# A change to a kernel

A Trainium2 kernel in raw Bass for eight cores. Each change is traced through the code before it is run; then its result is given, and at the end why.

## The inputs

From the reference program:

~~~python
D_MODEL = 1024
BATCH = 8
SEQ = 2048
DEPTH = 1
DEC_BATCH = 128
DEC_SEQ = 1
PAST_LEN = 16384
D_MIX = 2 * D_MODEL
SSD_WIDTH = (3 * D_MIX) // 4
SSD_HEAD_DIM = 64
SSD_HEADS = SSD_WIDTH // SSD_HEAD_DIM
SSD_GROUPS = 4
SSD_HEADS_PER_GROUP = SSD_HEADS // SSD_GROUPS
SSD_STATE = 64
SSD_CONV_W = 4
SSD_CHUNK = 128
CONV_DIM = SSD_WIDTH + 2 * SSD_GROUPS * SSD_STATE
POOL_WIDTH = D_MIX - SSD_WIDTH
POOL_WINDOWS = (2, 4, 8, 16)
POOL_GROUPS = len(POOL_WINDOWS)
POOL_GROUP_DIM = POOL_WIDTH // POOL_GROUPS
POOL_MAX = max(POOL_WINDOWS)
D_FF = 128 * ((8 * D_MODEL // 3 + 127) // 128)
FFN_CONV_W = 3
IN_COLS = SSD_WIDTH + CONV_DIM + SSD_HEADS + POOL_WIDTH
EPS = 1e-6
def setup_inputs(seed: int = 0) -> dict:
    key = jax.random.key(seed)
    ks = jax.random.split(key, 24)
    f32 = jnp.float32
    L = DEPTH
    def nrm(k, shape, scale):
        return jax.random.normal(k, shape, f32) * scale
    dt0 = jnp.exp(jax.random.uniform(ks[10], (L, SSD_HEADS), f32, math.log(1e-3), math.log(1e-1)))
    return {
        "x_prompt": nrm(ks[0], (BATCH, SEQ, D_MODEL), 1.0),
        "x_sample": nrm(ks[1], (DEC_BATCH, DEC_SEQ, D_MODEL), 1.0),
        "state_ssm": nrm(ks[2], (L, DEC_BATCH, SSD_HEADS, SSD_HEAD_DIM, SSD_STATE), 0.1),
        "state_conv": nrm(ks[3], (L, DEC_BATCH, SSD_CONV_W - 1, CONV_DIM), 1.0),
        "state_pool": nrm(ks[4], (L, DEC_BATCH, POOL_MAX - 1, POOL_WIDTH), 1.0),
        "state_ffn_conv": nrm(ks[5], (L, DEC_BATCH, FFN_CONV_W - 1, 2 * D_FF), 1.0),
        "norm1_w": 1.0 + nrm(ks[6], (L, D_MODEL), 0.02),
        "w_in": nrm(ks[7], (L, D_MODEL, IN_COLS), D_MODEL ** -0.5),
        "conv_w": nrm(ks[8], (L, SSD_CONV_W, CONV_DIM), SSD_CONV_W ** -0.5),
        "conv_b": nrm(ks[9], (L, CONV_DIM), 0.02),
        "dt_bias": dt0 + jnp.log(-jnp.expm1(-dt0)),
        "a_log": jnp.log(jax.random.uniform(ks[11], (L, SSD_HEADS), f32, 1.0, 16.0)),
        "d_skip": 1.0 + nrm(ks[12], (L, SSD_HEADS), 0.1),
        "ssd_norm_w": 1.0 + nrm(ks[13], (L, SSD_WIDTH), 0.02),
        "pool_w": nrm(ks[14], (L, POOL_GROUPS, POOL_GROUP_DIM, POOL_GROUP_DIM), POOL_GROUP_DIM ** -0.5),
        "pool_scale": 1.0 + nrm(ks[15], (L, POOL_WIDTH), 0.1),
        "w_out": nrm(ks[16], (L, D_MIX, D_MODEL), D_MIX ** -0.5),
        "norm2_w": 1.0 + nrm(ks[17], (L, D_MODEL), 0.02),
        "w_up": nrm(ks[18], (L, D_MODEL, 2 * D_FF), D_MODEL ** -0.5),
        "ffn_conv_w": nrm(ks[19], (L, FFN_CONV_W, 2 * D_FF), FFN_CONV_W ** -0.5),
        "ffn_conv_b": nrm(ks[20], (L, 2 * D_FF), 0.02),
        "w_down": nrm(ks[21], (L, D_FF, D_MODEL), D_FF ** -0.5),
        "final_norm_w": 1.0 + nrm(ks[22], (D_MODEL,), 0.02),
    }
~~~

## The kernel

This version passes the check below. Parts that the changes do not touch are left out, as marked.

~~~python
import contextlib
import numpy as np
import concourse.bass as bass
import concourse.mybir as mybir
from concourse.bass_utils import run_bass_kernel_spmd
F32 = mybir.dt.float32
BF16 = mybir.dt.bfloat16
AF = mybir.ActivationFunctionType
ALU = mybir.AluOpType
AX = mybir.AxisListType
NCORES = 8
D = 1024
SEQ = 2048
NS = 16
H = 24
P = 64
NST = 64
G = 4
SSDW = 1536
CONVD = 2048
POOLW = 512
DFF = 2816
INC = 4120
EPS = 1e-6
# ... lines 25 to 28 left out
NEGBIG = -30000.0
class Signal:
    def __init__(self, nc, stack, name, table, step=1):
        self.sem = stack.enter_context(nc.semaphore(name))
        self.table = table.setdefault(name, {})
        self.step = step
        self.count = 0
    def did(self, *event):
        self.count += self.step
        self.table[event] = self.count
        return self.sem, self.step
    def after(self, *event):
        return self.sem, self.table.get(event, 1)
    def total(self):
        return self.sem, max(self.table.values(), default=1)
def bc(ap, shape):
    return ap.to_broadcast(list(shape))
def build_pass(table):
    nc = bass.Bass("TRN2", target_bir_lowering=False)
    def dram(name, shape, kind, dt=F32):
        return nc.dram_tensor(name, list(shape), dt, kind=kind).ap()
    EI, EO = "ExternalInput", "ExternalOutput"
# ... lines 51 to 90 left out
    def signal(name, step=1):
        return Signal(nc, st, name, table, step)
    def sb(stack, name, shape, dt=F32):
        return stack.enter_context(nc.sbuf_tensor(name, list(shape), dt))
    ps = st.enter_context(nc.psum_tensor("ps", [128, 8, 512], F32))
    ident = sb(st, "ident", [128, 128])
    identb = sb(st, "identb", [128, 128], BF16)
    tri = sb(st, "tri", [128, 128])
    ones = sb(st, "ones", [128, 128])
    negtri = sb(st, "negtri", [128, 128], BF16)
    tri16 = sb(st, "tri16", [128, 128], BF16)
# ... lines 102 to 112 left out
    def cw(k, c):
        return vecA[:, 16 + k * 16 + c:17 + k * 16 + c]
    def cb(c):
        return vecA[:, 80 + c:81 + c]
    def fw(k, c):
        return vecB[:, k * 44 + c:k * 44 + c + 1]
    def fb(c):
        return vecB[:, 132 + c:133 + c]
# ... lines 121 to 156 left out
    ssd_mm = signal("ssd_mm")
    ssd_act = signal("ssd_act")
    ssd_dve = signal("ssd_dve")
    ssd_pool = signal("ssd_pool")
# ... lines 161 to 168 left out
    dt_act = signal("dt_act")
    dt_dve = signal("dt_dve")
# ... lines 171 to 209 left out
    WA = sb(ws, "WA", [128, 8 * INC + 16 * D], BF16)
# ... lines 211 to 250 left out
    PC = 16
    NIT = 3 * (P // PC)
# ... lines 253 to 259 left out
    with nc.Block() as block:
# ... lines 261 to 355 left out
            def rstd(col, n, rows, ev):
                e.activation(col, col, AF.Ln, scale=1.0 / n, bias=eps_t[0:rows, :]).then_inc(*smp_act.did(ev, "ln"))
                e.wait_ge(*smp_act.after(ev, "ln"))
                e.activation(col, col, AF.Exp, scale=-0.5).then_inc(*smp_act.did(ev, "rstd"))
# ... lines 360 to 413 left out
        def _(e):
            e.wait_ge(*const_made.after("tri"))
            e.tensor_copy(identb[:], ident[:]).then_inc(*const_dve.did("identb"))
            e.tensor_copy(tri16[:], tri[:]).then_inc(*const_dve.did("tri16"))
# ... lines 418 to 438 left out
            def bcw(k):
                return bc(cw3[:, k, :].unsqueeze(2), [128, 16, NS])
# ... lines 441 to 472 left out
            e.tensor_tensor(Tb[:, 0, :], B_r[:], C_r[:], ALU.mult).then_inc(*smp_dve.did("bc"))
            e.wait_ge(*smp_dve.after("bc"))
            e.tensor_reduce(cb_r[:], Tb[:, 0, :], AX.X, ALU.add).then_inc(*smp_dve.did("cb_r"))
            for i in range(NIT):
# ... lines 477 to 482 left out
            e.wait_ge(*smp_dve.after("state_y", NIT - 1))
            e.tensor_tensor(y_r[:], y_r[:], bc(dec_r[:].unsqueeze(2), [128, 3, P]), ALU.mult).then_inc(*smp_dve.did("y_dec"))
            e.wait_ge(*smp_dve.after("y_dec"))
            e.scalar_tensor_tensor(y_r[:].rearrange("p s d -> p (s d)"), dtx_r[:].rearrange("p s d -> p (s d)"),
                                   cb_r[:, 0:1], y_r[:].rearrange("p s d -> p (s d)"),
                                   ALU.mult, ALU.add).then_inc(*smp_dve.did("y_r"))
            e.tensor_tensor(dtx_s[:].rearrange("p (h d) -> p h d", h=H),
                            xbc_tok[:, 0:SSDW].rearrange("p (h d) -> p h d", h=H),
                            bc(D_bc[0:NS, :].unsqueeze(2), [NS, H, P]), ALU.mult).then_inc(*smp_dve.did("xD"))
            e.wait_ge(*y_tok_ld.after())
            e.wait_ge(*smp_dve.after("xD"))
# ... lines 494 to 497 left out
            e.tensor_tensor(ycatTs[:, 0:12, :], ps[:, 2, 0:12 * NS].rearrange("p (k t) -> p k t", k=12),
                            bc(ssdw.unsqueeze(2), [128, 12, NS]), ALU.mult).then_inc(*smp_dve.did("ycat"))
            e.wait_ge(*xs_in_ld.after("res"))
            for hh in range(2):
# ... lines 502 to 592 left out
    pst = contextlib.ExitStack()
    xin = sb(pst, "xin", [128, D])
    hnT = [sb(pst, f"hnT{i}", [128, 8, T1], BF16) for i in range(2)]
    Rst = [sb(pst, f"Rst{i}", [128, 3 + T1]) for i in range(4)]
    Acc = [sb(pst, f"Acc{i}", [128, T1]) for i in range(6)]
    xc = [sb(pst, f"xc{i}", [128, 4, T1], BF16) for i in range(2)]
    halo = sb(pst, "halo", [128, 16, 3])
    x_tok = [sb(pst, f"x_tok{i}", [128, 2, SSDW], BF16) for i in range(2)]
    BT16 = sb(pst, "BT16", [128, 2, T1], BF16)
    Cz = [sb(pst, f"Cz{i}", [128, 4, T1], BF16) for i in range(2)]
    Bz = [sb(pst, f"Bz{i}", [128, 2, 4, 128], BF16) for i in range(2)]
    V = sb(pst, "V", [128, 4, 15 + T1])
    SA = [sb(pst, f"SA{g}", [128, 15 + T1]) for g in range(2)]
    SB = [sb(pst, f"SB{g}", [128, 15 + T1]) for g in range(2)]
    mT16 = sb(pst, "mT16", [128, 4, T1], BF16)
    dt_tok = [sb(pst, f"dt_tok{i}", [128, 2 * H]) for i in range(2)]
    lndt = [sb(pst, f"lndt{i}", [128, 2 * H]) for i in range(2)]
    sm = [sb(pst, f"sm{i}", [128, 3, 2 * H]) for i in range(2)]
    nacum = [sb(pst, f"nacum{i}", [128, 2 * H]) for i in range(2)]
    dtA = sb(pst, "dtA", [128, 2 * H])
    dtA16 = [sb(pst, f"dtA16{i}", [128, 2, 2 * H], BF16) for i in range(2)]
    w2 = [sb(pst, f"w2{i}", [128, 2 * H]) for i in range(2)]
    cdecH = [sb(pst, f"cdecH{i}", [128, 2, 12]) for i in range(2)]
    xw = sb(pst, "xw", [128, SSDW], BF16)
    CBsb = sb(pst, "CBsb", [128, 4, 128], BF16)
    EM = [sb(pst, f"EM{i}", [128, 4, 128], BF16) for i in range(4)]
    zy = [sb(pst, f"zy{i}", [128, SSDW]) for i in range(2)]
    y1b = sb(pst, "y1b", [128, SSDW], BF16)
    ss = [sb(pst, f"ss{i}", [128, 5]) for i in range(2)]
    junkB = sb(pst, "junkB", [128, 384], BF16)
    Dmat = sb(pst, "Dmat", [128, H, 128], BF16)
    H32 = sb(pst, "H32", [128, 768])
    H16 = sb(pst, "H16", [128, 768], BF16)
    ycatS = sb(pst, "ycatS", [128, 12, 128], BF16)
    ycatP = sb(pst, "ycatP", [128, 4, T1], BF16)
    xres = sb(pst, "xres", [128, D])
    L = 15 + T1
    NCH = SEQ // 128
    SUMS = []
    WIN = []
    for g in range(4):
        cur, lo = V[:, g, :], 0
# ... lines 635 to 641 left out
    LASTSUM = [0, 2, 5, 9]
    GPOS = (0, 1, 2, 3, 4, 6, 8, 10, 11, 12)
    ZPOS = (5, 7, 9)
    SLOTS = range(-4, NCH + 1)
    def heads(v, n):
        return bc(v.unsqueeze(2), [128, n, P])
    def is_chunk(c):
        return 0 <= c < NCH
    def next_tile(c):
        t = c // 2 + 1
        return t if 0 <= t < NT1 else None
    def proj_place(c, pos):
        n = 13 * (c + 4) + pos
        m = n - 2
        while m >= 0:
            pc, pp = m // 13 - 4, m % 13
            if (pp in ZPOS and is_chunk(pc + 1)) or (pp in GPOS and next_tile(pc) is not None):
                return 4 + n % 2, (pc, pp)
            m -= 2
        return 4 + n % 2, None
    def y_bank(c, b):
        return (3 * c + b) % 2
    def wait(e, sig, *event):
        if event in sig.table:
            e.wait_ge(*sig.after(*event))
    with nc.Block() as block:
# ... lines 668 to 682 left out
        def gate_mm(e, c, b):
            if not is_chunk(c + 1):
                return
            t, j = (c + 1) // 2, (c + 1) % 2
            bank, held = proj_place(c, ZPOS[b])
            if held:
                wait(e, proj_free, *held)
            for kc in range(8):
                m = e.matmul(ps[:, bank, :], hnT[t % 2][:, kc, j * 128:(j + 1) * 128],
                             w_in_sb[:, kc, b * 512:(b + 1) * 512], start=kc == 0, stop=kc == 7)
            m.then_inc(*proj_mm.did(c, ZPOS[b]))
        def decay_mm(e, c, k):
            if not is_chunk(c):
                return
            t, j = c // 2, c % 2
            if k == 0:
                wait(e, dt_dve, t, "lo")
                wait(e, res_dve, c - 2, 1)
            elif k == 1:
                wait(e, res_dve, c - 2, 0)
            else:
                wait(e, ssd_act, c, "E", k - 2)
            for h in range(4 * k, 4 * k + 4):
                A = ps[:, 2 + k % 2, (h % 4) * 128:(h % 4 + 1) * 128]
                hj = j * H + h
                e.matmul(A, bc(dtA16[t % 2][:, 0, hj:hj + 1], [128, 128]), tri16[:], start=True, stop=False)
                e.matmul(A, bc(dtA16[t % 2][:, 1, hj:hj + 1], [128, 128]), tri16[:], start=False, stop=False)
                m = e.matmul(A, identb[:], negtri[:], start=False, stop=True)
            m.then_inc(*ssd_mm.did(c, "decay", k))
        def yoff_mm(e, c, b):
            if not is_chunk(c):
                return
            t, j = c // 2, c % 2
            if b == 0:
                wait(e, ssd_act, c - 1, "H16")
                wait(e, init_pool, "H16")
                wait(e, chan_act, t, 15, 1)
                if j == 0:
                    wait(e, dt_dve, t, "acum")
                else:
                    wait(e, win_act, t, 3)
            elif b == 1:
                wait(e, cb_act, c)
            else:
                wait(e, ssd_dve, c, "y1b", 0)
            col = b * 512
            while col < (b + 1) * 512:
                g = col // 384
                n = min((g + 1) * 384, (b + 1) * 512) - col
                src = (g // 2) * 384 + col - g * 384
                m = e.matmul(ps[:, 6 + b % 2, col - b * 512:col - b * 512 + n],
                             Cz[t % 2][:, g, j * 128:(j + 1) * 128], H16[:, src:src + n])
                col += n
            m.then_inc(*ssd_mm.did(c, "yoff", b))
        def yadd_mm(e, c, b):
            if not is_chunk(c):
                return
            n = 3 * c + b - 2
            wait(e, ssd_dve, c, "y1b", b)
            wait(e, y_dve, n // 3, "gated", n % 3)
            e.matmul(ps[:, y_bank(c, b), :], identb[:], y1b[:, b * 512:(b + 1) * 512], start=True, stop=False,
                     skip_group_check=True).then_inc(*ssd_mm.did(c, "yadd", b))
        def ydiag_mm(e, c, k):
            if not is_chunk(c):
# ... lines 747 to 751 left out
            if j == 0 and k == 0:
                wait(e, chan_act, t, "tok", 2)
            wait(e, ssd_dve, c, "M", k)
            for h in range(4 * k, 4 * k + 4):
                yo = ps[:, y_bank(c, b), h % 8 * 64:(h % 8 + 1) * 64]
                xh = x_tok[t % 2][:, j, h * 64:(h + 1) * 64]
                e.matmul(yo, EM[(6 * c + k) % 4][:, h % 4, :], xh, start=False, stop=False, skip_group_check=True)
                m = e.matmul(yo, Dmat[:, h, :], xh, start=False, stop=h % 8 == 7, skip_group_check=True)
            m.then_inc(*ssd_mm.did(c, "ydiag", k))
        def state_mm(e, c, jj):
            if not is_chunk(c):
                return
            t, j = c // 2, c % 2
            wait(e, ssd_dve, c, "y1b", 2 - jj)
            wait(e, chan_dve, t, "Bz")
            wait(e, ssd_pool, c, "xw")
            for a in range(2):
                g = 2 * jj + a
                m = e.matmul(ps[:, 6 + jj, 0:384], Bz[t % 2][:, j, g, :], xw[:, g * 384:(g + 1) * 384],
                             start=a == 0, stop=a == 1)
            m.then_inc(*ssd_mm.did(c, "state", jj))
        def y_transpose(e, c, b):
            if not is_chunk(c):
# ... lines 775 to 789 left out
        def out_proj(e, c, hh):
            if not is_chunk(c):
                return
            j = c % 2
            if hh == 0:
                wait(e, y_dve, c, "ycat", 2)
                wait(e, win_act, c // 2, 3)
            for kc in range(16):
                lhs = ycatS[:, kc, :] if kc < 12 else ycatP[:, kc - 12, j * 128:(j + 1) * 128]
                m = e.matmul(ps[:, 3 - hh, :], lhs, w_out_sb[:, kc, hh * 512:(hh + 1) * 512], start=kc == 0, stop=kc == 15)
            m.then_inc(*out_mm.did(c, hh))
        def hn_transpose(e, c, half):
# ... lines 802 to 804 left out
            if half == 0:
                wait(e, norm_act, c, "xn")
                wait(e, hn_dve, c - 1, 0)
                wait(e, ssd_dve, s, "state", 0)
                wait(e, chan_act, s // 2 + 1, "tok", 2 * (s % 2))
            else:
                wait(e, hn_dve, c - 1, 1)
                wait(e, ssd_dve, s, "state", 1)
            for i in range(4):
                kc = half * 4 + i
                m = e.transpose(ps[:, 6 + half, i * 128:(i + 1) * 128], xin[:, kc * 128:(kc + 1) * 128], ident[:])
            m.then_inc(*hn_tr.did(c, half))
        def chan_transpose(e, c, q):
# ... lines 818 to 821 left out
            if q % 2 == 0:
                wait(e, ssd_dve, c, "state", 0)
                wait(e, dt_dve, t, "bias") if q else wait(e, dt_dve, t - 1, "acum")
            else:
                wait(e, hn_dve, c + 4, 1)
# ... lines 827 to 832 left out
        def small_mm(e, c):
# ... lines 834 to 844 left out
            else:
                wait(e, chan_act, t, "tok", 2)
                wait(e, dt_dve, t, "dtA")
                e.matmul(ps[:, 6, 0:2 * H], tri[:], dtA[:])
                e.matmul(ps[:, 6, 2 * H:4 * H], ones[:], dtA[:]).then_inc(*dt_mm.did(t, "acum"))
        def pool_proj(e, c, half):
# ... lines 851 to 853 left out
            if half == 0:
                wait(e, win_dve, t)
                wait(e, chan_act, t + 1, "tok", 1)
                wait(e, hn_dve, c + 4, 1)
                wait(e, ssd_dve, c, "state", 1)
            else:
                wait(e, dt_dve, t + 1, "bias")
                wait(e, ssd_dve, c, "state", 0)
            for g in (2 * half, 2 * half + 1):
                m = e.matmul(ps[:, 7 - half, (g % 2) * T1:(g % 2 + 1) * T1], pw16[:, g, :], mT16[:, g, :])
            m.then_inc(*pool_mm.did(t, half))
        def cb_mm(e, c):
            if not is_chunk(c):
                return
            t, j = c // 2, c % 2
            wait(e, chan_act, t, 15, 1)
            wait(e, chan_act, t, 13)
            wait(e, win_act, t, 1) if j else wait(e, chan_dve, t, "Bz")
            wait(e, ssd_dve, c - 1, "state", 1)
            for g in range(4):
                m = e.matmul(ps[:, 7, g * 128:(g + 1) * 128], BT16[:, g // 2, j * 128:(j + 1) * 128],
                             Cz[t % 2][:, g, j * 128:(j + 1) * 128])
            m.then_inc(*cb_mmed.did(c))
        @block.tensor
        def _(e):
# ... lines 879 to 925 left out
            for q in range(4):
                if q < 2:
                    e.wait_ge(*ssd_dve.after(NCH - 1, "state", q))
                else:
                    e.wait_ge(*tail_act.after("conv", q - 2))
# ... lines 931 to 939 left out
            for q in range(6):
                e.wait_ge(*(ssd_dve.after(NCH - 1, "state", 1) if q < 2 else tail_act.after("state", q - 2)))
                e.wait_ge(*y_dve.after(NCH - 1, "gated", 2))
                e.transpose(ps[:, q % 2, 0:128], H32[:, q * 128:(q + 1) * 128], ident[:]).then_inc(*tail_pe.did("state", q))
        def exp_sums(e, c):
            if c % 2 or not is_chunk(c):
                return
            t = c // 2
            s = sm[t % 2][:].rearrange("p a h -> p (a h)")
            wait(e, dt_dve, t, "nacum")
            e.activation(s, s, AF.Exp).then_inc(*ssd_act.did(t, "sm"))
        def decay_exp(e, c, k):
            if not is_chunk(c):
                return
            t, j = c // 2, c % 2
            n = 6 * c + k - 4
            wait(e, ssd_mm, c, "decay", k)
            wait(e, ssd_mm, n // 6, "ydiag", n % 6)
            for h in range(4 * k, 4 * k + 4):
                hj = j * H + h
                m = e.activation(EM[(6 * c + k) % 4][:, h % 4, :], ps[:, 2 + k % 2, (h % 4) * 128:(h % 4 + 1) * 128],
                                 AF.Exp, bias=nacum[t % 2][:, hj:hj + 1], scale=1.0)
            m.then_inc(*ssd_act.did(c, "E", k))
        def group_tap(e, c, i):
            t = next_tile(c)
            if t is None:
                return
            gi, pos = 10 * (c % 2) + i, GPOS[i]
            bank, _held = proj_place(c, pos)
            wait(e, proj_mm, c, pos)
            if gi >= 16:
                wait(e, win_pool, t, "shift")
                wait(e, init_pool, "V")
                e.activation(V[:, gi - 16, 15:15 + T1], ps[:, bank, 0:T1], AF.Copy).then_inc(*proj_free.did(c, pos))
                return
            n = 16 * t + gi
            wait(e, conv_dve, n - 4, 2)
            wait(e, conv_pool, n - 4, "save")
            e.activation(Rst[n % 4][:, 3:3 + T1], ps[:, bank, 0:T1], AF.Copy).then_inc(*conv_act.did(n, "raw"))
            m = n - 6
            wait(e, chan_act, m // 16, m % 16, *((1,) if m % 16 >= 14 else ()))
            e.activation(Acc[n % 6][:], ps[:, bank, 0:T1], AF.Copy, scale=cw(3, gi)).then_inc(*proj_free.did(c, pos))
        def group_silu(e, c, i):
            t = next_tile(c)
# ... lines 984 to 988 left out
            if gi >= 14:
                wait(e, ssd_mm, 2 * t - 3, "yoff", 2)
                wait(e, cb_mmed, 2 * t - 3)
                wait(e, init_pool, "Cz")
                for a in range(2):
                    sl = slice(a * 64, (a + 1) * 64)
                    e.activation(Cz[t % 2][sl, 2 * (gi - 14) + a, :], Acc[n % 6][sl, :], AF.Silu,
                                 bias=cb(gi)[sl, :]).then_inc(*chan_act.did(t, gi, a))
                return
            if q == 3:
# ... lines 999 to 1001 left out
            else:
                m = 3 * t + q - 2
                wait(e, chan_tr, m // 3, m % 3)
                dst = xc[(3 * t + q) % 2][:, gi % 4, :]
            e.activation(dst, Acc[n % 6][:], AF.Silu, bias=cb(gi)).then_inc(*chan_act.did(t, gi))
        def chan_tok(e, c, q):
            t = next_tile(c)
            if t is None or q == 3:
                return
            wait(e, chan_tr, t, q)
            wait(e, ssd_mm, 2 * t - 3, "ydiag", 5)
            wait(e, ssd_pool, 2 * t - 3, "xw")
            e.activation(x_tok[t % 2][:, :, q * 512:(q + 1) * 512],
                         ps[:, 6 + q % 2, :].bitcast(BF16).rearrange("p (j x) -> p j x", j=2),
                         AF.Copy).then_inc(*chan_act.did(t, "tok", q))
        def hn_square(e, c):
            if not is_chunk(c):
                return
            e.wait_ge(*xin_ld.after(c))
            wait(e, norm_act, c - 1, "sq")
            wait(e, y_act, c - 5, "sq", 1)
            wait(e, y_act, c - 6, "yn")
            wait(e, y_dve, c - 6, "yn")
            wait(e, norm_act, c - 2, "xn")
            e.activation(junk[:], xin[:], AF.Square, scale=D ** -0.5, accum_out=ss[c % 2][:, 4:5]).then_inc(*norm_act.did(c, "sq"))
        def rstd(e, c):
            cols = slice(0 if is_chunk(c - 1) else 4, 5 if is_chunk(c + 4) else 4)
            if cols.start == cols.stop:
                return
            s = ss[c % 2][:, cols]
            wait(e, y_act, c - 1, "sq", 1)
            wait(e, y_dve, c - 1, "sq", 3)
            wait(e, norm_act, c + 4, "sq")
            e.activation(s, s, AF.Ln, bias=eps_t[:], scale=1.0).then_inc(*norm_act.did(c, "ln"))
            e.wait_ge(*norm_act.after(c, "ln"))
            e.activation(s, s, AF.Exp, scale=-0.5).then_inc(*norm_act.did(c, "rstd"))
        def hn_scale(e, c):
            if not is_chunk(c):
                return
            wait(e, norm_act, c - 4, "rstd")
            e.activation(xin[:], xin[:], AF.Copy, scale=ss[c % 2][:, 4:5]).then_inc(*norm_act.did(c, "xn"))
        def y_scale(e, c, g):
            if not is_chunk(c):
                return
            wait(e, norm_act, c + 1, "rstd")
            yg = zy[c % 2][:, g * 384:(g + 1) * 384]
            e.activation(yg, yg, AF.Copy, scale=ss[(c + 1) % 2][:, g:g + 1]).then_inc(*y_act.did(c, "yn"))
        def softplus(e, c):
            t = next_tile(c)
            if t is None or c % 2 == 0:
                return
            d = dt_tok[t % 2][:]
            wait(e, dt_dve, t, "bias")
            e.activation(d, d, AF.Exp).then_inc(*dt_act.did(t, "exp"))
            e.wait_ge(*dt_act.after(t, "exp"))
            e.activation(d, d, AF.Ln, bias=1.0, scale=1.0).then_inc(*dt_act.did(t, "dt"))
            e.wait_ge(*dt_act.after(t, "dt"))
            e.activation(lndt[t % 2][:], d, AF.Ln).then_inc(*dt_act.did(t, "ln"))
        def gate_silu(e, c, b):
            if not is_chunk(c + 1):
                return
            pos = ZPOS[b]
            wait(e, proj_mm, c, pos)
            wait(e, y_tr, c - 1, b)
            e.activation(zy[(c + 1) % 2][:, b * 512:(b + 1) * 512], ps[:, proj_place(c, pos)[0], :],
                         AF.Silu).then_inc(*proj_free.did(c, pos))
        def state_cast(e, c):
            if not is_chunk(c) or c == NCH - 1:
                return
            wait(e, ssd_dve, c, "state", 1)
            wait(e, ssd_mm, c, "yoff", 2)
            e.activation(H16[:], H32[:], AF.Copy).then_inc(*ssd_act.did(c, "H16"))
        def y_square(e, c, g):
            if not is_chunk(c):
                return
            wait(e, y_dve, c, "gated", g)
            wait(e, norm_act, c + 4, "sq") if g == 0 else wait(e, y_act, c, "sq", 0)
            e.activation(junk[:, 0:384], zy[c % 2][:, g * 384:(g + 1) * 384], AF.Square, scale=384 ** -0.5,
                         accum_out=ss[(c + 1) % 2][:, g:g + 1]).then_inc(*y_act.did(c, "sq", g))
        def pool_scale_out(e, c):
            if c % 2 or not is_chunk(c):
                return
            t = c // 2
            for g in range(4):
                wait(e, pool_mm, t, g // 2)
                wait(e, out_mm, c - 1, 1)
                e.activation(ycatP[:, g, :], ps[:, 7 - g // 2, (g % 2) * T1:(g % 2 + 1) * T1], AF.Copy,
                             scale=pscale[:, g:g + 1]).then_inc(*win_act.did(t, g))
        def cb_copy(e, c):
            if not is_chunk(c):
                return
            wait(e, cb_mmed, c)
            wait(e, ssd_dve, c - 1, "M", 5)
            e.activation(CBsb[:].rearrange("p g l -> p (g l)"), ps[:, 7, :], AF.Copy).then_inc(*cb_act.did(c))
        @block.scalar
# ... lines 1097 to 1143 left out
                if q:
                    e.wait_ge(*tail_st.after("conv", q - 1))
                e.activation(stage[0:3, 0:512], ps[0:3, 6 + q % 2, :], AF.Copy).then_inc(*tail_act.did("conv", q))
            e.wait_ge(*tail_pe.after("pool"))
            e.wait_ge(*tail_st.after("conv", 3))
            e.activation(stage[0:15, 0:512], ps[0:15, 6, :], AF.Copy).then_inc(*tail_act.did("pool"))
            e.wait_ge(*tail_st.after("pool"))
            for q in range(6):
                e.wait_ge(*tail_pe.after("state", q))
                e.activation(stage[:, q * 128:(q + 1) * 128], ps[:, q % 2, 0:128], AF.Copy).then_inc(*tail_act.did("state", q))
        def chunk_scales(e, c):
            if c % 2 or not is_chunk(c):
                return
            t = c // 2
            wait(e, ssd_act, t, "sm")
            wait(e, ssd_pool, c - 3, "xw")
            e.tensor_tensor(w2[t % 2][:], sm[t % 2][:, 1, :], dt_tok[t % 2][:], ALU.mult).then_inc(*ssd_dve.did(t, "w2"))
            wait(e, ssd_pool, c - 3, "decay")
            for a in range(2):
                src = sm[t % 2][a * 64:(a + 1) * 64, 2, :].rearrange("p (j jj x) -> p j jj x", j=2, jj=2)
                for j in range(2):
                    m = e.tensor_copy(cdecH[t % 2][a * 64:(a + 1) * 64, j, :].rearrange("p (jj r) -> p jj r", jj=2),
                                      src[:, j, :, 6 * a:6 * a + 6])
                    m.then_inc(*ssd_dve.did(t, "cdecH", a, j) if (a, j) != (1, 1) else ssd_dve.did(t, "cdecH"))
        def y_off(e, c, b):
            if not is_chunk(c):
                return
            t, j = c // 2, c % 2
            wait(e, ssd_mm, c, "yoff", b)
            wait(e, ssd_act, t, "sm")
            wait(e, ssd_mm, c - 1, "yadd", b)
            e.tensor_tensor(y1b[:, b * 512:(b + 1) * 512].rearrange("p (h d) -> p h d", d=P),
                            ps[:, 6 + b % 2, :].rearrange("p (h d) -> p h d", d=P),
                            heads(sm[t % 2][:, 0, j * H + 8 * b:j * H + 8 * b + 8], 8),
                            ALU.mult).then_inc(*ssd_dve.did(c, "y1b", b))
        def mix(e, c, k):
            if not is_chunk(c):
# ... lines 1181 to 1183 left out
            M = EM[(6 * c + k) % 4]
            lo = 4 * k
            while lo < 4 * k + 4:
# ... lines 1187 to 1189 left out
                m = e.tensor_tensor(Mg, Mg, bc(CBsb[:, g, :].unsqueeze(1), [128, hi - lo, 128]), ALU.mult)
                m.then_inc(*ssd_dve.did(c, "M", k) if hi == 4 * k + 4 else ssd_dve.did(c, "M", k, "part"))
                lo = hi
        def conv(e, c, i):
# ... lines 1194 to 1205 left out
        def gated(e, c, b):
            if not is_chunk(c):
                return
            blk = zy[c % 2][:, b * 512:(b + 1) * 512]
            wait(e, ssd_mm, c, "ydiag", 2 * b + 1)
            wait(e, proj_free, c - 1, ZPOS[b])
            e.tensor_tensor(blk, ps[:, y_bank(c, b), :], blk, ALU.mult).then_inc(*y_dve.did(c, "gated", b))
        def y_square2(e, c, g):
            if not is_chunk(c):
                return
            wait(e, y_dve, c, "gated", 2)
            wait(e, y_dve, c - 1, "sq", 3) if g == 2 else wait(e, y_dve, c, "sq", 2)
            yg = zy[c % 2][:, g * 384:(g + 1) * 384]
            e.scalar_tensor_tensor(junkB[:], yg, 1.0 / 384, yg, ALU.mult, ALU.mult,
                                   accum_out=ss[(c + 1) % 2][:, g:g + 1]).then_inc(*y_dve.did(c, "sq", g))
        def y_scale2(e, c):
            if not is_chunk(c):
                return
            wait(e, norm_act, c + 1, "rstd")
            for g in (0, 2, 3):
                yg = zy[c % 2][:, g * 384:(g + 1) * 384]
                m = e.tensor_scalar(yg, yg, ss[(c + 1) % 2][:, g:g + 1], None, ALU.mult)
                m.then_inc(*y_dve.did(c, "yn") if g == 3 else y_dve.did(c, "yn", g))
        def y_evict(e, c, b):
            if not is_chunk(c):
                return
            wait(e, y_tr, c, b)
            wait(e, out_mm, c - 1, 1)
            e.tensor_tensor(ycatS[:, b * 4:b * 4 + 4, :], ps[:, 2 + b % 2, :].rearrange("p (k t) -> p k t", k=4),
                            bc(ssdw[:, b * 4:b * 4 + 4].unsqueeze(2), [128, 4, 128]),
                            ALU.mult).then_inc(*y_dve.did(c, "ycat", b))
        def state_add(e, c, jj):
            if not is_chunk(c):
                return
            wait(e, ssd_mm, c, "state", jj)
            wait(e, ssd_pool, c, "decay")
            e.tensor_tensor(H32[:, jj * 384:(jj + 1) * 384], ps[:, 6 + jj, 0:384], H32[:, jj * 384:(jj + 1) * 384],
                            ALU.add).then_inc(*ssd_dve.did(c, "state", jj))
        def residual(e, c, hh):
            if not is_chunk(c):
                return
            e.wait_ge(*xres_ld.after(c))
            wait(e, out_mm, c, hh)
            e.tensor_tensor(xres[:, hh * 512:(hh + 1) * 512], ps[:, 3 - hh, :], xres[:, hh * 512:(hh + 1) * 512],
                            ALU.add).then_inc(*res_dve.did(c, hh))
        def hn_evict(e, c, half):
            if not is_chunk(c):
                return
            t, j = c // 2, c % 2
            wait(e, hn_tr, c, half)
            wait(e, proj_mm, c - 5, 12)
            wait(e, proj_mm, c - 5, 9)
            e.tensor_tensor(hnT[t % 2][:, half * 4:half * 4 + 4, j * 128:(j + 1) * 128],
                            ps[:, 6 + half, :].rearrange("p (k t) -> p k t", k=4),
                            bc(n1w[:, half * 4:half * 4 + 4].unsqueeze(2), [128, 4, 128]),
                            ALU.mult).then_inc(*hn_dve.did(c, half))
        def b_evict(e, c):
            t = next_tile(c)
            if t is None or c % 2 == 0:
                return
            wait(e, chan_tr, t, 3)
            wait(e, ssd_mm, 2 * t - 3, "state", 1)
            wait(e, init_pool, "Bz")
            src = ps[:, 7, :].bitcast(BF16).rearrange("p (j x) -> p j x", j=2)
            for q in range(4):
                i, a = q // 2, q % 2
                m = e.tensor_copy(Bz[t % 2][:, :, q, a * 64:(a + 1) * 64], src[:, :, i * 128 + a * 64:i * 128 + (a + 1) * 64])
                m.then_inc(*chan_dve.did(t, "Bz") if q == 3 else chan_dve.did(t, "Bz", q))
        def dt_bias_add(e, c):
            t = next_tile(c)
            if t is None or c % 2:
                return
            wait(e, dt_mm, t, "dt")
            wait(e, ssd_dve, t - 2, "w2")
            e.tensor_tensor(dt_tok[t % 2][:].rearrange("p (j h) -> p j h", j=2),
                            ps[:, 6, 0:2 * H].rearrange("p (j h) -> p j h", j=2),
                            bc(dtb_bc[:].unsqueeze(1), [128, 2, H]), ALU.add).then_inc(*dt_dve.did(t, "bias"))
        def dt_split(e, c):
            t = next_tile(c)
            if t is None or c % 2 == 0:
                return
            d16 = dtA16[t % 2]
            wait(e, dt_act, t, "ln")
            wait(e, dt_mm, t - 1, "acum")
            e.tensor_tensor(dtA[:].rearrange("p (j h) -> p j h", j=2), dt_tok[t % 2][:].rearrange("p (j h) -> p j h", j=2),
                            bc(a_bc[:].unsqueeze(1), [128, 2, H]), ALU.mult).then_inc(*dt_dve.did(t, "dtA"))
            e.wait_ge(*dt_dve.after(t, "dtA"))
            wait(e, ssd_mm, 2 * t - 3, "decay", 5)
            e.tensor_copy(d16[:, 0, :], dtA[:]).then_inc(*dt_dve.did(t, "hi"))
            e.wait_ge(*dt_dve.after(t, "hi"))
            e.tensor_tensor(d16[:, 1, :], dtA[:], d16[:, 0, :], ALU.subtract).then_inc(*dt_dve.did(t, "lo"))
        def dt_sums(e, c):
            t = next_tile(c)
            if t is None or c % 2 == 0:
                return
            s = sm[t % 2]
            wait(e, dt_mm, t, "acum")
            wait(e, ssd_dve, t - 2, "cdecH")
            wait(e, ssd_dve, 2 * t - 3, "y1b", 2)
            e.tensor_copy(s[:, 0::2, :], ps[:, 6, 0:4 * H].rearrange("p (a h) -> p a h", a=2)).then_inc(*dt_dve.did(t, "acum"))
            e.wait_ge(*dt_dve.after(t, "acum"))
            wait(e, ssd_act, 2 * t - 3, "E", 5)
            e.tensor_tensor(s[:, 1, :], s[:, 2, :], s[:, 0, :], ALU.subtract).then_inc(*dt_dve.did(t, "dend"))
            e.tensor_tensor(nacum[t % 2][:], lndt[t % 2][:], s[:, 0, :], ALU.subtract).then_inc(*dt_dve.did(t, "nacum"))
        def window_mean(e, c, g):
            if c % 2 or not is_chunk(c):
                return
            t = c // 2
            wait(e, win_pool, t, "sum", LASTSUM[g])
            wait(e, pool_mm, t - 1, 1)
            m = e.scalar_tensor_tensor(mT16[:, g, :], WIN[g][:, 15:L], 1.0 / (2 << g), V[:, g, 15:L], ALU.mult, ALU.subtract)
            if t == 0:
                n = (2 << g) - 1
                m.then_inc(*win_dve.did(g, "all"))
                if g:
                    e.wait_ge(*win_dve.after(t, g - 1, "m"))
                e.tensor_tensor(edge[:, 0:n], WIN[g][:, 15:15 + n], invc[:, 0:n], ALU.mult).then_inc(*win_dve.did(g, "mean"))
                e.wait_ge(*win_dve.after(g, "mean"))
                m = e.tensor_tensor(mT16[:, g, 0:n], edge[:, 0:n], V[:, g, 15:15 + n], ALU.subtract)
            m.then_inc(*win_dve.did(t) if g == 3 else win_dve.did(t, g, "m"))
# ... lines 1326 to 1374 left out
        def history_load(e, n):
            if not 0 <= n < 16 * NT1:
                return
            wait(e, conv_dve, n - 4, 2)
            wait(e, conv_pool, n - 4, "save")
            wait(e, conv_pool, n - 16, "save")
            wait(e, init_pool, "halo")
            e.tensor_copy(Rst[n % 4][:, 0:3], halo[:, n % 16, :]).then_inc(*conv_pool.did(n, "load"))
        def history_save(e, n):
            wait(e, conv_act, n, "raw")
            e.wait_ge(*conv_pool.after(n, "load"))
            e.tensor_copy(halo[:, n % 16, :], Rst[n % 4][:, T1:T1 + 3]).then_inc(*conv_pool.did(n, "save"))
        def weigh_x(e, c):
            if not is_chunk(c):
                return
            t, j = c // 2, c % 2
            wait(e, ssd_dve, t, "w2")
            wait(e, chan_act, t, "tok", 2)
            wait(e, ssd_mm, c - 1, "state", 1)
            e.tensor_tensor(xw[:].rearrange("p (h d) -> p h d", h=H), x_tok[t % 2][:, j, :].rearrange("p (h d) -> p h d", h=H),
                            heads(w2[t % 2][:, j * H:(j + 1) * H], H), ALU.mult).then_inc(*ssd_pool.did(c, "xw"))
        def decay_state(e, c):
            if not is_chunk(c):
                return
            t, j = c // 2, c % 2
            wait(e, ssd_dve, t, "cdecH")
            wait(e, ssd_dve, c - 1, "state", 1)
            wait(e, ssd_act, c - 1, "H16")
            wait(e, init_pool, "H32")
            Hv = H32[:].rearrange("p (h d) -> p h d", d=P)
            e.tensor_tensor(Hv, Hv, heads(cdecH[t % 2][:, j, :], 12), ALU.mult).then_inc(*ssd_pool.did(c, "decay"))
        def window_sum(e, c, n):
            if c % 2 or not is_chunk(c):
                return
            t = c // 2
            g, step, lo, src, dst = SUMS[n]
# ... lines 1411 to 1417 left out
            else:
                wait(e, win_pool, t, "shift")
            e.tensor_tensor(dst[:, lo:L], src[:, lo:L], src[:, lo - step:L - step], ALU.add).then_inc(*win_pool.did(t, "sum", n))
        def window_shift(e, c):
            t = next_tile(c)
            if c % 2 == 0 or t is None or t == 0:
                return
            wait(e, win_dve, t - 1)
            wait(e, win_pool, t - 1, "sum", 9)
            e.tensor_copy(V[:, :, 0:15], V[:, :, T1:T1 + 15]).then_inc(*win_pool.did(t, "shift"))
# ... lines 1428 to 1495 left out
    R = sb(fst, "R", [128, 4, 2 + T2])
    A = sb(fst, "A", [128, 6, T2])
# ... lines 1498 to 1506 left out
    SW = 22 * NS
# ... lines 1508 to 1512 left out
    UPB = []
    for g4 in range(6):
        lo, hi = 4 * g4, min(22, 4 * g4 + 4)
        UPB += [(lo, hi), (22 + lo, 22 + hi)]
    up_block = {cc: b for b, (lo, hi) in enumerate(UPB) for cc in range(lo, hi)}
    LAST = NT2 - 1
    SJ = 4
    def norm_blocks(t):
        return [(j, 128) for j in range(4)] + ([(SJ, NS)] if t == LAST else [])
    def Rt(half, fc):
        return R[:, 2 * half + fc % 2, :]
    def At(half, fc):
        return A[:, 3 * half + fc % 3, :]
    def dn_bank(j):
        return 6 if j % 2 == 0 else 4
    def c3(v):
        return v.rearrange("p (c b) -> p c b", c=22)
    with nc.Block() as block:
        def load_rows(e, t, j):
            n = 128 if j < SJ else NS
            if j >= 2:
                e.wait_ge(*f_hn_tr.after(t, j - 2, 1))
            elif t:
                e.wait_ge(*f_hn_tr.after(t - 1, j + 2, 1))
            r0 = t * T2 + j * 128
            e.dma_start(out=xb[0:n, j % 2, :], in_=x2s[r0:r0 + n, :]).then_inc(*xb_ld[j % 2].did(t, j))
        def load_residual(e, t, j):
            n = 128 if j < SJ else NS
            if j >= 2:
                e.wait_ge(*y_st[j % 2].after(t, j - 2))
            elif t == LAST:
                e.wait_ge(*stf_tr.after(10))
            elif t:
                e.wait_ge(*y_st[j].after(t - 1, j + 2))
            r0 = t * T2 + j * 128
            e.dma_start(out=xr[0:n, j % 2, :], in_=x2s[r0:r0 + n, :]).then_inc(*xr_ld[j % 2].did(t, j))
        def store_rows(e, t, j):
            n = 128 if j < SJ else NS
            r0 = t * T2 + j * 128
            e.wait_ge(*dn_dve.after(t, j, "y"))
            e.dma_start(out=y_p[r0:r0 + n, :] if j < SJ else y_s, in_=xr[0:n, j % 2, :]).then_inc(*y_st[j % 2].did(t, j))
        def halves(v):
            return v.rearrange("p (a b) -> p a b", a=2)
# ... lines 1556 to 1568 left out
        def final_rstd(e, t, j):
            n = 128 if j < SJ else NS
            sq = ssq2[0:n, 5 + j % 2:6 + j % 2]
            e.wait_ge(*dn_dve.after(t, j, "add", 1))
            if t == LAST and j == 0:
                e.wait_ge(*up_pool.after(t, 21, 1, "save"))
            e.activation(junk2[0:n], halves(xr[0:n, j % 2, :]), AF.Square, accum_out=sq).then_inc(*dn_act.did(t, j, "sq"))
            e.wait_ge(*dn_act.after(t, j, "sq"))
            e.activation(sq, sq, AF.Ln, scale=1.0 / D, bias=eps_t[0:n, :]).then_inc(*dn_act.did(t, j, "ln"))
            e.wait_ge(*dn_act.after(t, j, "ln"))
            e.activation(sq, sq, AF.Exp, scale=-0.5).then_inc(*dn_act.did(t, j, "rstd"))
        def gate_silu(e, t, fc):
            e.wait_ge(*up_dve.after(t, fc, 0, 1))
            e.activation(At(0, fc), At(0, fc), AF.Silu).then_inc(*up_act.did(t, fc, "silu"))
        def gate_mult(e, t, fc):
            e.wait_ge(*up_act.after(t, fc, "silu"))
            e.wait_ge(*up_dve.after(t, fc, 1, 1))
            e.tensor_tensor(actT[:, fc, :], At(0, fc), At(1, fc), ALU.mult).then_inc(*up_dve.did(t, fc, "act"))
        def tap(e, t, fc, half, k):
            cc = 22 * half + fc
            if k == 0:
                e.wait_ge(*up_act.after(t, fc, half, "tap"))
                e.wait_ge(*up_pool.after(t, fc, half, "load"))
            else:
                e.wait_ge(*up_dve.after(t, fc, half, 0))
            e.scalar_tensor_tensor(At(half, fc), Rt(half, fc)[:, k:k + T2], fw(k, cc), At(half, fc),
                                   ALU.mult, ALU.add).then_inc(*up_dve.did(t, fc, half, k))
        def hn_evict2(e, t, j, n):
            dst = hn2T[:, :, j * 128:j * 128 + n] if j < SJ else hnS[:]
            for half in range(2):
                e.wait_ge(*f_hn_tr.after(t, j, half))
                e.tensor_tensor(dst[:, half * 4:half * 4 + 4, :],
                                ps[:, 2 * (j % 2) + half, 0:4 * n].rearrange("p (k t) -> p k t", k=4),
                                bc(n2w[:, half * 4:half * 4 + 4].unsqueeze(2), [128, 4, n]),
                                ALU.mult).then_inc(*f_hn_dve.did(t, j, half))
        def residual_rows(e, t, j):
            n = 128 if j < SJ else NS
            e.wait_ge(*xr_ld[j % 2].after(t, j))
            for hh in range(2):
                e.wait_ge(*dn_mm.after(t, j, hh))
                e.tensor_tensor(xr[0:n, j % 2, hh * 512:(hh + 1) * 512], ps[0:n, dn_bank(j) + hh, :],
                                xr[0:n, j % 2, hh * 512:(hh + 1) * 512], ALU.add).then_inc(*dn_dve.did(t, j, "add", hh))
        def final_rows(e, t, j):
            n = 128 if j < SJ else NS
            e.wait_ge(*dn_act.after(t, j, "rstd"))
            e.wait_ge(*fnw_in.after())
            e.scalar_tensor_tensor(xr[0:n, j % 2, :], xr[0:n, j % 2, :], ssq2[0:n, 5 + j % 2:6 + j % 2], fnw_bc[0:n, :],
                                   ALU.mult, ALU.mult).then_inc(*dn_dve.did(t, j, "y"))
        def hn_transpose2(e, t, j, n):
            e.wait_ge(*f_norm_act.after(t, j, "xn"))
            for half in range(2):
                b = 2 * (j % 2) + half
                if j >= 2:
                    e.wait_ge(*f_hn_dve.after(t, j - 2, half))
                elif t:
                    e.wait_ge(*up_act.after(t - 1, 20 + half, j, "tap"))
                for q in range(4):
                    kc = half * 4 + q
                    tr = e.transpose(ps[:, b, q * n:(q + 1) * n], xb[0:n, j % 2, kc * 128:(kc + 1) * 128], ident[0:n, 0:n])
                tr.then_inc(*f_hn_tr.did(t, j, half))
# ... lines 1629 to 1787 left out
                def wb(k):
                    return bc(vecB[:, k * 44 + half * 22:k * 44 + half * 22 + 22].unsqueeze(2), [128, 22, NS])
# ... lines 1790 to 1793 left out
                e.tensor_tensor(acc, acc, wb(3), ALU.add).then_inc(*smp_up_dve.did(half, "bias"))
# ... lines 1795 to 1864 left out
def build_nc():
    table = {}
    build_pass(table)
    return build_pass(table)
_NC_CACHE = {}
def kernel(x_prompt, x_sample, state_ssm, state_conv, state_pool, state_ffn_conv,
# ... lines 1871 to 1910 left out
    R = res.results
# ... lines 1912 to 1926 left out
~~~

## The check

Each version is built for the chip and then run in the instruction-level simulator with its race detector on. The run must end, and the outputs must be finite and agree with the reference within bounds. A version can fail by a data race, a semaphore race, a deadlock, NaN or inf, wrong values, a read of memory that it has not written, or a refusal by the build. The simulator fills memory that was never written with NaN and refuses most reads of bytes that still belong to an earlier tile.

## Change 1, to the kernel above

~~~diff
--- before.py
+++ after.py
@@ -606,12 +606,13 @@
     SB = [sb(pst, f"SB{g}", [128, 15 + T1]) for g in range(2)]
     mT16 = sb(pst, "mT16", [128, 4, T1], BF16)
     dt_tok = [sb(pst, f"dt_tok{i}", [128, 2 * H]) for i in range(2)]
-    lndt = [sb(pst, f"lndt{i}", [128, 2 * H]) for i in range(2)]
+    lndt = sb(pst, "lndt", [128, 2 * H])
     sm = [sb(pst, f"sm{i}", [128, 3, 2 * H]) for i in range(2)]
-    nacum = [sb(pst, f"nacum{i}", [128, 2 * H]) for i in range(2)]
+    nacum = sb(pst, "nacum", [128, 2 * H])
+    nac16 = [sb(pst, f"nac16{i}", [128, 3, 2 * H], BF16) for i in range(2)]
     dtA = sb(pst, "dtA", [128, 2 * H])
     dtA16 = [sb(pst, f"dtA16{i}", [128, 2, 2 * H], BF16) for i in range(2)]
-    w2 = [sb(pst, f"w2{i}", [128, 2 * H]) for i in range(2)]
+    w2 = sb(pst, "w2", [128, 2 * H])
     cdecH = [sb(pst, f"cdecH{i}", [128, 2, 12]) for i in range(2)]
     xw = sb(pst, "xw", [128, SSDW], BF16)
     CBsb = sb(pst, "CBsb", [128, 4, 128], BF16)
@@ -696,18 +697,22 @@
                 return
             t, j = c // 2, c % 2
             if k == 0:
-                wait(e, dt_dve, t, "lo")
+                wait(e, dt_dve, t, "nacum")
                 wait(e, res_dve, c - 2, 1)
             elif k == 1:
                 wait(e, res_dve, c - 2, 0)
             else:
                 wait(e, ssd_act, c, "E", k - 2)
+            A4 = ps[:, 2 + k % 2, :].rearrange("p (h l) -> p h l", h=4)
+            e.matmul(A4, identb[:], bc(negtri[:].unsqueeze(1), [128, 4, 128]), start=True, stop=False, skip_group_check=True)
+            for part in range(3):
+                row = nac16[t % 2][:, part, j * H + 4 * k:j * H + 4 * k + 4]
+                e.matmul(A4, identb[:], bc(row.unsqueeze(2), [128, 4, 128]), start=False, stop=False, skip_group_check=True)
             for h in range(4 * k, 4 * k + 4):
-                A = ps[:, 2 + k % 2, (h % 4) * 128:(h % 4 + 1) * 128]
                 hj = j * H + h
-                e.matmul(A, bc(dtA16[t % 2][:, 0, hj:hj + 1], [128, 128]), tri16[:], start=True, stop=False)
-                e.matmul(A, bc(dtA16[t % 2][:, 1, hj:hj + 1], [128, 128]), tri16[:], start=False, stop=False)
-                m = e.matmul(A, identb[:], negtri[:], start=False, stop=True)
+                for part in range(2):
+                    m = e.matmul(A4[:, h % 4, :], bc(dtA16[t % 2][:, part, hj:hj + 1], [128, 128]), tri16[:], start=False,
+                                 stop=h % 4 == 3 and part == 1, skip_group_check=True)
             m.then_inc(*ssd_mm.did(c, "decay", k))
         def yoff_mm(e, c, b):
             if not is_chunk(c):
@@ -955,10 +960,7 @@
             n = 6 * c + k - 4
             wait(e, ssd_mm, c, "decay", k)
             wait(e, ssd_mm, n // 6, "ydiag", n % 6)
-            for h in range(4 * k, 4 * k + 4):
-                hj = j * H + h
-                m = e.activation(EM[(6 * c + k) % 4][:, h % 4, :], ps[:, 2 + k % 2, (h % 4) * 128:(h % 4 + 1) * 128],
-                                 AF.Exp, bias=nacum[t % 2][:, hj:hj + 1], scale=1.0)
+            m = e.activation(EM[(6 * c + k) % 4][:], ps[:, 2 + k % 2, :].rearrange("p (h l) -> p h l", h=4), AF.Exp)
             m.then_inc(*ssd_act.did(c, "E", k))
         def group_tap(e, c, i):
             t = next_tile(c)
@@ -1056,7 +1058,8 @@
             e.wait_ge(*dt_act.after(t, "exp"))
             e.activation(d, d, AF.Ln, bias=1.0, scale=1.0).then_inc(*dt_act.did(t, "dt"))
             e.wait_ge(*dt_act.after(t, "dt"))
-            e.activation(lndt[t % 2][:], d, AF.Ln).then_inc(*dt_act.did(t, "ln"))
+            wait(e, dt_dve, t - 1, "rest", 0)
+            e.activation(lndt[:], d, AF.Ln).then_inc(*dt_act.did(t, "ln"))
         def gate_silu(e, c, b):
             if not is_chunk(c + 1):
                 return
@@ -1156,8 +1159,8 @@
                 return
             t = c // 2
             wait(e, ssd_act, t, "sm")
-            wait(e, ssd_pool, c - 3, "xw")
-            e.tensor_tensor(w2[t % 2][:], sm[t % 2][:, 1, :], dt_tok[t % 2][:], ALU.mult).then_inc(*ssd_dve.did(t, "w2"))
+            wait(e, ssd_pool, c - 1, "xw")
+            e.tensor_tensor(w2[:], sm[t % 2][:, 1, :], dt_tok[t % 2][:], ALU.mult).then_inc(*ssd_dve.did(t, "w2"))
             wait(e, ssd_pool, c - 3, "decay")
             for a in range(2):
                 src = sm[t % 2][a * 64:(a + 1) * 64, 2, :].rearrange("p (j jj x) -> p j jj x", j=2, jj=2)
@@ -1306,7 +1309,15 @@
             e.wait_ge(*dt_dve.after(t, "acum"))
             wait(e, ssd_act, 2 * t - 3, "E", 5)
             e.tensor_tensor(s[:, 1, :], s[:, 2, :], s[:, 0, :], ALU.subtract).then_inc(*dt_dve.did(t, "dend"))
-            e.tensor_tensor(nacum[t % 2][:], lndt[t % 2][:], s[:, 0, :], ALU.subtract).then_inc(*dt_dve.did(t, "nacum"))
+            r, n16 = nacum, nac16[t % 2]
+            wait(e, ssd_mm, 2 * t - 3, "decay", 5)
+            e.tensor_tensor(r[:], lndt[:], s[:, 0, :], ALU.subtract).then_inc(*dt_dve.did(t, "rest", 0))
+            for part in range(3):
+                e.wait_ge(*dt_dve.after(t, "rest", part))
+                e.tensor_copy(n16[:, part, :], r[:]).then_inc(*dt_dve.did(*((t, "part", part) if part < 2 else (t, "nacum"))))
+                if part < 2:
+                    e.wait_ge(*dt_dve.after(t, "part", part))
+                    e.tensor_tensor(r[:], r[:], n16[:, part, :], ALU.subtract).then_inc(*dt_dve.did(t, "rest", part + 1))
         def window_mean(e, c, g):
             if c % 2 or not is_chunk(c):
                 return
@@ -1392,7 +1403,7 @@
             wait(e, chan_act, t, "tok", 2)
             wait(e, ssd_mm, c - 1, "state", 1)
             e.tensor_tensor(xw[:].rearrange("p (h d) -> p h d", h=H), x_tok[t % 2][:, j, :].rearrange("p (h d) -> p h d", h=H),
-                            heads(w2[t % 2][:, j * H:(j + 1) * H], H), ALU.mult).then_inc(*ssd_pool.did(c, "xw"))
+                            heads(w2[:, j * H:(j + 1) * H], H), ALU.mult).then_inc(*ssd_pool.did(c, "xw"))
         def decay_state(e, c):
             if not is_chunk(c):
                 return
~~~

### Trace

1. The hunks, in diff order.
- Buffers: `lndt`, `nacum` and `w2` go from two copies to one. `nac16` (two of [128, 3, 48] bf16) is new.
- `decay_mm`: the k = 0 wait becomes `dt_dve (t, "nacum")`. Banks 2 and 3 get a full-bank start matmul, three full-bank adds, then two adds per head.
- `decay_exp`: four biased Exp calls become one over the bank, into `EM`.
- `softplus`: a wait on `dt_dve (t-1, "rest", 0)`, and a write to the single `lndt`.
- `chunk_scales`: the wait moves from `ssd_pool (c-3, "xw")` to `(c-1, "xw")`, and `w2` is single.
- `dt_sums`: a wait on `ssd_mm (2t-3, "decay", 5)`, then a three-part split with new events.
- `weigh_x`: reads the single `w2`.

2. Space. Each fp32 [128, 48] copy takes 192 bytes per partition. Three are dropped, 576 bytes. `nac16` takes 2 × 3 × 48 × 2 = 576 bytes. The total does not move.

3. Does the new matmul sum give the old exponent? Formerly the bank held cumulative dtA at column l plus `negtri`, and Exp added `nacum` per partition. Now `identb` as stationary copies the moving operand: `negtri` repeated over four heads, then `row[p, h]` repeated over l. With k = 2, j = 1, the row slice is columns 24 + 8 = 32 to 35, matching `hj = j * H + h` for h = 8 to 11. The two `dtA16` matmuls then add the cumulative sum on each head's 128 columns. The terms are the same in a different order. The bias at partition p is added at output row p, because the identity keeps the row. Exp without a bias, as in `e.activation(s, s, AF.Exp)`, then gives the same quantity.

4. Precision. `nacum` is split into bf16 high, the bf16 of the remainder, and the bf16 of the second remainder. Each part carries 8 significant bits, so three cover about fp32 precision. Accumulation is fp32. Where `negtri` is zero, nothing large is added. Where it is -30000, Exp gives zero either way. Values agree.

5. Written bits. The first matmul has `start=True` and covers all 512 columns and 128 partitions. The Trainium skill's PSUM page says such a write clears the bank's bits over the quadrants written, then overwrites and sets the bits. All later matmuls have `start=False`, so every one adds. No second start falls inside the group; the old code had a start per head, the new one only one. `stop` is set only on head 3, part 1, and `skip_group_check=True` is on every call. `ydiag_mm` treats its bank likewise, with a full-bank start in `yadd_mm` and `stop=h % 8 == 7` on slices.

6. Operand legality. Moving operands are bf16 [128, 4, 128], 512 columns, with a zero step in a free dimension; the output is one fp32 bank of 2 KiB. The partition dimension steps one row in each. The Trainium skill puts the moving limit at 128×512, which is met. `EM[...]` and the PSUM view given to Exp are both [128, 4, 128].

7. Bank order. For k = 2 to 5, `wait(e, ssd_act, c, "E", k - 2)` precedes the start matmul. There is now one "E" increment after one whole-bank Exp, so it covers all four heads. For k = 0 and 1 the `res_dve` waits (c-2, half 1 on bank 2, half 0 on bank 3) stay. At c = 1, `res_dve` for chunk -1 is not in the table; the bank's previous reader is Exp of chunk 0, k = 4. What separates them sits in the queue order and `ydiag_mm`, partly left out, but the first PE write to the bank comes after exactly the same queue point and waits as before, except for a stronger one.

8. Does dropping `"lo"` leave `dtA16` unguarded? `"lo"` and `"nacum"` both count on `dt_dve`, incremented by VectorE alone. `dt_sums` for t waits for `dt_mm (t, "acum")`, which `small_mm` issues after `dt_dve (t, "dtA")`; `dt_split` issues "dtA", "hi", "lo" in a row. So "nacum" is later than "lo" in the count, and the new wait covers both.

9. Can that later wait close a cycle? "nacum" of tile t needs the PE's "acum" matmul, in the odd slot 2t-1. If `decay_mm(2t, 0)` stood ahead of that matmul in the PE queue, the kernel would hang. The call sequence in the tensor body is left out. The printed evidence points the other way: k = 0 also waits for the residual of chunk c-2, worked in slot c-1, and `yoff_mm(c, 0)` with j = 0 waits for `dt_dve (t, "acum")`. k = 2 waits for "E" of k = 0, which sits behind `exp_sums` and therefore behind "nacum". No printed line closes a cycle. For j = 1 the value has long been reached.

10. The three-part chain, t = 1. "rest",0 is written after `e.wait_ge(*dt_dve.after(t, "acum"))`, and `s[:, 0, :]` is ready. Part 0: wait "rest",0, copy, signal "part",0, wait it, subtract, signal "rest",1. Part 1 repeats with "rest",2. Part 2 waits "rest",2 and signals "nacum". The Trainium skill warns that VectorE needs a semaphore for a read after its own write; each such read here has its wait. The single `nacum` is rewritten only after the tile's own "acum" count, which lies beyond the previous tile's "nacum".

11. `nac16` reuse. Tile t overwrites what tile t-2 filled, read by chunks 2t-4 and 2t-3. `wait(e, ssd_mm, 2 * t - 3, "decay", 5)` stands before the first copy. For t = 7 that is chunk 11, the last of tile 5. For t = 0 and 1 there is no earlier reader. This wait cannot add a cycle, since `(2t-3, "E", 5)` just above already implies it.

12. `lndt` reuse. The only printed reader is the "rest",0 subtraction. ScalarE waits `dt_dve (t-1, "rest", 0)` before rewriting, and that work belongs to slot 2t-3, two slots earlier. The tile t read follows `dt_act (t, "ln")`, which VectorE waits for in `dt_split`.

13. `w2` reuse. At c = 4 the writer waits for `xw` of chunk 3, the last reader of tile 1's values. Could that stall? `xw(3)` needs w2 of tile 1, tokens, and the state matmul of chunk 2, none of which needs w2 of tile 2. VectorE must pass `state_add(3)` in any case, which itself depends on `xw(3)`. Pool's read waits for `ssd_dve (t, "w2")`. `cdecH` stays double with its old wait.

14. `exp_sums` rewrites `s` in place after "nacum", and the only new reader of `s`, "rest",0, precedes that event. The `EM` slot waits in `decay_exp` are unchanged. Events in the signal table are distinct tuples, and the second build pass knows all of them.

15. Weighing. The sum, the bits, the space and each single buffer close. The riskiest new access is the PE read of `nac16`; `wait(e, dt_dve, t, "nacum")` orders it after the write, and the "decay",5 wait orders the next write after it. The residual risk is the unseen PE order of step 9, a deadlock if it were adverse. The forecast is a pass.

Verdict before the run: it passes the check (chance of passing: 85 in 100).

### Result

The version passed the check. It also gave the right result on a Trainium2 chip.

## Why change 1 passed

A near version produced NaN or inf:

~~~text
NonfiniteError: dt.float32@ps_set+1024:[[4096, 128], [1, 512]]_acted has 378 nonfinite elements, 0.5767822265625%
~~~

From that version to this one:

~~~diff
--- before.py
+++ after.py
@@ -704,16 +704,15 @@
             else:
                 wait(e, ssd_act, c, "E", k - 2)
-            for h in range(4 * k, 4 * k + 4):
-                A = ps[:, 2 + k % 2, (h % 4) * 128:(h % 4 + 1) * 128]
-                hj = j * H + h
-                e.matmul(A, bc(dtA16[t % 2][:, 0, hj:hj + 1], [128, 128]), tri16[:], start=True, stop=False, skip_group_check=True)
-                e.matmul(A, bc(dtA16[t % 2][:, 1, hj:hj + 1], [128, 128]), tri16[:], start=False, stop=False,
-                         skip_group_check=True)
             A4 = ps[:, 2 + k % 2, :].rearrange("p (h l) -> p h l", h=4)
+            e.matmul(A4, identb[:], bc(negtri[:].unsqueeze(1), [128, 4, 128]), start=True, stop=False, skip_group_check=True)
             for part in range(3):
                 row = nac16[t % 2][:, part, j * H + 4 * k:j * H + 4 * k + 4]
                 e.matmul(A4, identb[:], bc(row.unsqueeze(2), [128, 4, 128]), start=False, stop=False, skip_group_check=True)
-            e.matmul(A4, identb[:], bc(negtri[:].unsqueeze(1), [128, 4, 128]), start=False, stop=True,
-                     skip_group_check=True).then_inc(*ssd_mm.did(c, "decay", k))
+            for h in range(4 * k, 4 * k + 4):
+                hj = j * H + h
+                for part in range(2):
+                    m = e.matmul(A4[:, h % 4, :], bc(dtA16[t % 2][:, part, hj:hj + 1], [128, 128]), tri16[:], start=False,
+                                 stop=h % 4 == 3 and part == 1, skip_group_check=True)
+            m.then_inc(*ssd_mm.did(c, "decay", k))
         def yoff_mm(e, c, b):
             if not is_chunk(c):
~~~

The place most likely to break is the start flag in `decay_mm`. The passing version issues one start per bank: `e.matmul(A4, identb[:], bc(negtri[:].unsqueeze(1), [128, 4, 128]), start=True, ...)`. It covers all 512 columns, so each later `start=False` matmul adds.

The near version put `start=True` on each head's first `dtA16` matmul, then added the `nac16` rows and `negtri` over the whole bank. The Trainium skill's PSUM page says a first matmul clears the written bits of the whole 2 KiB bank on its quadrants, not only of its own columns. Head 3's start therefore left the bits of heads 0 to 2 clear. The first full-bank `nac16` matmul overwrote their cumulative sums and added only on head 3. The exponent of heads 0 to 2 then held the negated sum without the sum itself that balances it, so it could grow large enough for Exp to overflow. The message fits: nonfinite elements in the `_acted` result of a 512-wide PSUM read. 378 of 65536 is 0.5768 %. Its offset of 1024 in a row of 4096 elements (8 banks of 512) is bank 2, which `decay_exp` reads for even k; the chunk is not printed.

The old per-head start was harmless because each head finished its three matmuls before the next head's start, and the biased Exp added `nacum` outside PSUM.

The trace in hindsight. The forecast was right. Step 5 decided it: one full-bank start, every later matmul adding, and the contrast with the old start per head. It is the very line that separates the near version.

Recounted: 576 bytes dropped and 576 added; columns 32 to 35 for k = 2, j = 1; chunk 11 for t = 7; chunk 3 for c = 4. 

Steps 7 and 9 rested on left-out lines: the PE call order and part of `ydiag_mm`. The pass settles step 9's open doubt about a cycle through "nacum", and in the simulator the reuse of `nac16`, `lndt` and `w2` in steps 11 to 13. The chip run gave the right result too.

To carry over. When PSUM sums mix matmuls over slices with matmuls over the whole bank, check that on each quadrant only the bank's first matmul carries the start flag, since each start clears the written bits of the whole bank on its quadrants.
